# A change to a kernel

A Trainium2 kernel in raw Bass. Each change is traced through the code before it is run; then its result is given, and at the end why.

## The inputs

From the reference program:

~~~python
D_MODEL = 1024
BATCH = 1
SEQ = 512
DEPTH = 1
N_MEM = 256
RMS_EPS = 1e-6
GN_EPS = 1e-5
ATT_HEADS = 8
ATT_HEAD_DIM = 64
ATT_WIDTH = ATT_HEADS * ATT_HEAD_DIM
ROT_DIM = ATT_HEAD_DIM // 4
ROPE_THETA = 500000.0
DILATED_PATTERNS = ((128, 1), (512, 4), (2048, 16))
RET_HEADS = 4
RET_HEAD_DIM = 128
RET_WIDTH = RET_HEADS * RET_HEAD_DIM
RET_CHUNK = 128
RET_ROPE_THETA = 10000.0
MIX_WIDTH = ATT_WIDTH + RET_WIDTH
IN_PROJ_WIDTH = 3 * ATT_WIDTH + 4 * RET_WIDTH
XATT_HEADS = 4
XATT_HEAD_DIM = D_MODEL // XATT_HEADS
FFN_HIDDEN = -(-(8 * D_MODEL) // (3 * 256)) * 256
DEPTH_2 = 2
HEAD_DIM = 64
LRU_WIDTH = D_MODEL // 2
LRU_BLOCKS = LRU_WIDTH // HEAD_DIM
SB_HEADS = D_MODEL // 256
FOX_HEADS = D_MODEL // 256
SB_WIDTH = SB_HEADS * HEAD_DIM
FOX_WIDTH = FOX_HEADS * HEAD_DIM
D_MIX = LRU_WIDTH + SB_WIDTH + FOX_WIDTH
CONV_WIDTH = 4
LRU_C = 8.0
D_FF = 2816
Q_BLOCK = 128
N_SUB = 3
EPS = 1e-6
N_IN = sum(SPLIT_SIZES)
_drawn_inputs = setup_inputs
def setup_inputs(seed=0):
    out = dict(first_inputs(seed))
    for name, value in second_inputs(seed + 1).items():
        if name != "x":
            out[name + "_2"] = value
    return out
def setup_inputs(seed=0):
    import zlib
    import numpy as np
    out = dict(_drawn_inputs(seed))
    spreads = {}
    factors = {'b_ada_2': 2.966,
     'b_fgate_2': 47.184,
     'conv_b_2': 5.288,
     'b_rgate_2': 63.413,
     'b_igate_2': 24.999,
     'g_qk_2': 5.613}
    for name, (base, spread) in spreads.items():
        noise = np.random.default_rng([zlib.crc32(name.encode()), seed]).standard_normal(out[name].shape)
        drawn = base * np.exp(spread * noise) if base else spread * noise
        out[name] = __import__('jax').numpy.asarray(drawn.astype(out[name].dtype))
    for name, factor in factors.items():
        out[name] = (out[name] * factor).astype(out[name].dtype)
    return out
~~~

## The kernel

This version passes the check below. Parts that the changes do not touch are left out, as marked.

~~~python
from collections import deque
from contextlib import ExitStack
import numpy as np
import concourse.bass as bass
from concourse import mybir
F32 = mybir.dt.float32
F32R = mybir.dt.float32r
ALU = mybir.AluOpType
ACT = mybir.ActivationFunctionType
AX = mybir.AxisListType
D = 1024
S = 512
KT = 8
TT = 4
NMEM = 256
FF = 2816
HALF = 11
# ... lines 18 to 20 left out
C_ID, C_TRI, C_NT, C_NONE, C_SADD, C_CADD, C_SMUL, C_PA, C_PR, C_SEL, C_ONE = (
    0, 128, 640, 768, 896, 1024, 1152, 1280, 1408, 1536, 1538)
CB_W = 1540
# ... lines 24 to 50 left out
    for at, dim, theta, width in ((0, 16, 500000.0, 64), (2, 128, 10000.0, 128)):
# ... lines 52 to 69 left out
def op_transpose(e, *a, **k):
# ... lines 71 to 73 left out
def op_tensor_tensor(e, *a, **k):
    return e.tensor_tensor(*a, **k)
def op_tensor_scalar(e, *a, **k):
    return e.tensor_scalar(*a, **k)
def op_scalar_tensor_tensor(e, *a, **k):
    return e.scalar_tensor_tensor(*a, **k)
def op_tensor_tensor_scan(e, *a, **k):
    return e.tensor_tensor_scan(*a, **k)
def op_tensor_tensor_reduce(e, *a, **k):
    return e.tensor_tensor_reduce(*a, **k)
def op_tensor_reduce(e, *a, **k):
    return e.tensor_reduce(*a, **k)
def op_tensor_copy(e, *a, **k):
    return e.tensor_copy(*a, **k)
def op_reciprocal(e, *a, **k):
# ... lines 89 to 94 stand in the diff
    def __init__(self):
        self.todo = {e: [] for e in ("sp", "pe", "act", "dve", "pool")}
        self.count = {}
        self.clock = dict.fromkeys(("sp", "pe", "act", "dve", "pool", "dma"), 0.0)
        self.done = {}
    @staticmethod
# ... lines 101 to 106 stand in the diff
            return max(n, 64) * (4 if args[1].dtype == F32 else 1) / 2400
        if op is op_transpose:
            return 0.06
        if engine == "act":
            return 0.19 + n / 1200
        if op is op_reciprocal:
            n *= 6
        elif op is op_tensor_tensor_scan:
            n *= 2
        return 0.07 + n / 960
    def put(self, engine, op, after, sem, by, args, kw):
        flat = []
        stack = list(after)
        while stack:
# ... lines 121 to 123 left out
            elif t is not None:
                flat.append(t)
        if sem is not None:
            self.count[sem] = self.count.get(sem, 0) + by
        self.todo[engine].append((op, args, kw, flat, sem, by))
        unit = "dma" if op is op_dma_start else engine
        start = max([self.clock[unit]] + [self.done.get(t, 0.0) + 0.1 for t in flat])
        self.clock[unit] = start + self.price(engine, op, args, kw)
        if sem is not None:
            self.done[(sem, self.count[sem])] = self.clock[unit] + (2.0 if unit == "dma" else 0.0)
        return (sem, self.count[sem]) if sem is not None else None
    def pe(self, op, after, *args, mark=False, **kw):
# ... lines 136 to 141 stand in the diff
        return self.put("pool", op, after, "pool", 1, args, kw)
    def dma(self, sem, op, after, *args, engine="sp", **kw):
        return self.put(engine, op, after, sem, 16, args, kw)
    def when(self, need):
        if need is None:
            return 0.0
        if isinstance(need, list):
            return max([0.0] + [self.when(x) for x in need])
        return self.done.get(need, 0.0) + 0.1
    def last(self, *engines):
        return [(e, self.count[e]) for e in engines if self.count.get(e)]
    def run(self, name, engine, sems):
        seen = {}
        for op, args, kw, after, sem, by in self.todo[name]:
            need = {}
            for s, v in after:
                need[s] = max(need.get(s, 0), v)
            for s in sorted(need):
                if seen.get(s, 0) < need[s]:
                    engine.wait_ge(sems[s], need[s])
                    seen[s] = need[s]
            ins = op(engine, *args, **kw)
            if sem is not None:
                ins.then_inc(sems[sem], by)
def build(nc, I, out):
    Q = Queues()
    base = (nc.sbuf_base + 127) // 128 * 128
    TB = 2048
    def at(name, off_bytes, shape, dt=F32):
        return nc.alloc_sbuf_tensor_at(name, shape, dt, offset=base + off_bytes)
    X = at("X", 0, [128, KT, S])
    HH = at("HH", 8 * TB, [128, KT, S], F32R)
    HL = at("HL", 16 * TB, [128, KT, S], F32R)
    NS, NW, SLAB = 3, 3, 2048
    WS = at("WS", 24 * TB, [128, NS, SLAB])
    WH = at("WH", 36 * TB, [128, NW, SLAB], F32R)
    WL = at("WL", 48 * TB, [128, NW, SLAB], F32R)
# ... lines 179 to 184 left out
    CB = const("CB", [128, CB_W])
    ACC = const("ACC", [128, 512])
    PC = const("PC", [128, 340])
# ... lines 188 to 190 left out
    NSM = 6
    SD = const("SD", [128, NSM, 16])
    RC = const("RC", [128, NSM, 16])
    CC = const("CC", [128, 8])
    CS = const("CS", [128, 8])
    EPS = const("EPS", [128, 4])
    SM = const("SM", [128, 4, 4])
    LAM = const("LAM", [128, 4, 4])
    FG = const("FG", [128, 6, 16])
    BF = const("BF", [128, 4])
    R0 = 66
    def region(name, t, shape, dt=F32):
        n = 4 * int(np.prod(shape[1:]))
        assert (R0 + t) * TB + n <= 103 * TB
        return at(name, int((R0 + t) * TB), shape, dt)
    SQ = region("SQ", 33, [128, 2, S])
    TM = region("TM", 35, [128, 2, S])
# ... lines 208 to 220 left out
    MH = region("MH", 0, [128, KT, NMEM], F32R)
    ML = region("ML", 4, [128, KT, NMEM], F32R)
# ... lines 223 to 229 left out
    GH = region("GH", 0, [128, HALF, S], F32R)
    GL = region("GL", 11, [128, HALF, S], F32R)
    Y1 = region("Y1", 22, [128, KT, S])
    SG = region("SG", 30, [128, 2, S])
    FXQ = region("FXQ", 0, [128, 2, S])
    FXK = region("FXK", 2, [128, 2, S])
    FXV = region("FXV", 4, [128, TT, 256])
    SBQ = region("SBQ", 6, [128, 2, S])
    SBK = region("SBK", 8, [128, 2, S])
    SBV = region("SBV", 10, [128, TT, 256])
    LA = region("LA", 12, [128, 4, S])
# ... lines 241 to 255 stand in the diff
    ring = deque([0, 1, 2, 3])
    held = set()
    def take(hold=False):
        b = next(x for x in ring if x not in held)
        ring.remove(b)
        ring.append(b)
        if hold:
            held.add(b)
        return b
    def let_go(b, tok):
        free[b] = tok
        held.discard(b)
    ident = CB[:, C_ID:C_ID + 128]
    def f(ap):
        return ap.bitcast(F32)
    def mm(out_, l, r, start, stop, *after, mark=False, skip=False):
        return Q.pe(op_matmul, (*after,), out_, l, r, start=start, stop=stop, skip_group_check=skip, mark=mark)
# ... lines 273 to 279 left out
    class Task:
# ... lines 281 to 284 left out
        def step(self):
            try:
                self.need = next(self.gen)
                self.steps += 1
            except StopIteration:
                self.over = True
    class Window:
        def __init__(self, gens, width, gate=None):
# ... lines 293 to 304 left out
        def step(self):
            best = min(self.options(), key=lambda x: x[0])
            t = best[1]
            if t is None:
                t = Task(self.rest.popleft())
                self.live.append(t)
                self.begun += 1
            t.step()
            if t.over:
                self.live.remove(t)
            self.over = not self.rest and not self.live
    chains = {}
    def chain(name, work):
        chains.setdefault(name, deque()).append(work if isinstance(work, Window) else Task(work))
    def best():
        for c in chains.values():
            while c and c[0].over:
                c.popleft()
        live = [(c[0].at(), n) for n, c in chains.items() if c]
        return min(live) if live else (None, None)
    def pump(most=3):
        for _ in range(most):
# ... lines 327 to 333 left out
    def drain(*names):
        while True:
            at_, name = best()
            if name is None or (names and not any(chains.get(n) for n in names)):
                return
            assert at_ < BLOCKED
            chains[name][0].step()
    def run(gen):
        for _ in gen:
            pump()
    items = []
    def w_cols(w, c0, n, kt=KT):
        v = w.rearrange("(k p) c -> p k c", p=128)
        items.append(("w", v[:, 0:kt, c0:c0 + n], (kt, n)))
# ... lines 348 to 361 left out
    def plan():
        w_in = I["w_in"][0]
        for c in range(14):
            w_cols(w_in, c * 256, 256)
        for c in range(4):
            w_cols(I["w_out"][0], c * 256, 256)
        for c in range(8):
            w_cols(I["w_kv_mem"][0], c * 256, 256)
        for c in range(4):
            w_cols(I["w_q_mem"][0], c * 256, 256)
        for c in range(4):
            w_cols(I["w_o_mem"][0], c * 256, 256)
        plan_ffn(I["w_gate_up"][0], I["w_down"][0])
# ... lines 375 to 382 stand in the diff
            plan_ffn(I["w_ffn_up_2"][l, 1], I["w_ffn_down_2"][l, 1])
    plan()
    weights = items
    items = []
    ada = []
    for l in range(2):
        v = I["w_ada_2"][l].rearrange("(p k) n -> p k n", k=8)
        for n in range(18):
            for kh in range(2):
                ada.append(("ada", v[:, 4 * kh:4 * kh + 4, n * 512:(n + 1) * 512], (l, n, kh)))
# ... lines 393 to 407 left out
    def emit_dma():
# ... lines 409 to 412 left out
        kind, src, dims = order[i]
# ... lines 414 to 440 left out
        yield [x[2] for x in pend]
        flush_ada()
    def emit_use():
        i = pos["use"]
        pos["use"] += 1
        kind, src, dims = order[i]
# ... lines 447 to 462 left out
        else:
# ... lines 464 to 467 left out
            hi = Q.act(op_activation, (ws_in[s], wh_free[h],), WH[:, h, 0:n], WS[:, s, 0:n], ACT.Copy)
            lo = Q.dve(op_tensor_tensor, (ws_in[s], hi, wh_free[h],), WL[:, h, 0:n], WS[:, s, 0:n], f(WH[:, h, 0:n]), ALU.subtract)
# ... lines 470 to 475 left out
    def next_slab():
# ... lines 477 to 482 left out
        kind, _, dims = weights[i]
        h = i % NW
        n = int(np.prod(dims))
        if kind == "w2":
            vh = WH[:, h, 0:n].rearrange("p (k t c) -> p k t c", k=dims[0], t=2)
            vl = WL[:, h, 0:n].rearrange("p (k t c) -> p k t c", k=dims[0], t=2)
        else:
            vh = WH[:, h, 0:n].rearrange("p (k c) -> p k c", k=dims[0])
            vl = WL[:, h, 0:n].rearrange("p (k c) -> p k c", k=dims[0])
        return i, vh, vl, ready[i]
    def done_slab(i, tok):
        wh_free[i % NW] = tok
    def mm3_w(out_, wh, wl, xh, xl, start, stop, *after, mark=False, skip=False):
        mm(out_, wh, xh, start, False, *after, skip=skip)
        mm(out_, wh, xl, False, False, skip=skip)
        return mm(out_, wl, xh, False, stop, mark=mark, skip=skip)
    def mm3_x(out_, xh, xl, wh, wl, start, stop, *after, mark=False):
# ... lines 500 to 512 stand in the diff
            if last:
                let_go(banks[m], evac(m0 + m, PB[banks[m]][:, 0:ntok], t))
                done_slab(i, t)
            if c % unit == unit - 1:
                yield
    def proj_tm(ntok, xh, xl, xt, evac):
        i, vh, vl, wt = next_slab()
        for b2 in range(ntok // 2):
            b = take(True)
            for u in range(2):
                j = 2 * b2 + u
                for k in range(KT):
                    t = mm3_x(PB[b][:, u * 256:(u + 1) * 256], xh[:, k, j * 128:(j + 1) * 128],
                              xl[:, k, j * 128:(j + 1) * 128], vh[:, k, :], vl[:, k, :],
                              k == 0, k == KT - 1, wt, xt[k], free[b] if k == 0 and u == 0 else None,
                              mark=(k == KT - 1))
# ... lines 529 to 532 left out
    small = [0]
    def stat(tile, b, sel, ng, first, tok, col=0, ntok=TT, last=True):
        for j in range(ntok):
            t = mm(PB[b][:, col + j * ng:col + (j + 1) * ng], tile[:, j * 128:(j + 1) * 128], sel,
                   first and j == 0, last and j == ntok - 1, tok, cb_in,
                   free[b] if first and j == 0 else None, mark=(j == ntok - 1), skip=True)
        return t
    def root(b, n, scale, eps, tok):
        s = small[0] % NSM
        small[0] += 1
        a = Q.act(op_activation, (tok, eps_tok, Q.last("dve"),), SD[:, s, 0:n], PB[b][:, 0:n], ACT.Sqrt, bias=EPS[:, eps:eps + 1],
                                         scale=scale)
        free[b] = a
        r = Q.dve(op_reciprocal, (a, Q.last("pe"),), RC[:, s, 0:n], SD[:, s, 0:n])
        return s, r
    def spread(b, s, ng, tok, ntok=TT):
        w = 128 // ng
        for j in range(ntok):
            for g in range(ng):
                c = j * ng + g
                t = mm(PB[b][g * w:(g + 1) * w, j * 128:(j + 1) * 128], RC[:, s, c:c + 1].to_broadcast([128, w]),
                       ident, True, True, tok, free[b] if j == 0 else None,
                       mark=(j == ntok - 1 and g == ng - 1))
        return t
    one = CB[:, C_ONE:C_ONE + 1]
    x_tok = [None] * KT
    sq_free = [None, None]
    h_tok = [None] * KT
    sqn = [0]
    def square(src, tok):
        i = sqn[0] % 2
        sqn[0] += 1
        t = Q.act(op_activation, (tok, sq_free[i],), SQ[:, i, :], src, ACT.Square)
        return i, t
# ... lines 567 to 575 left out
        sq_free[i] = u
# ... lines 577 to 594 left out
    def rms_h(tok, a_col, s_col, par, sb=6, rb=5):
        s, r = root(sb, TT, 1.0 / D, 0, tok)
        yield r
        rt = spread(rb, s, 1, r)
        yield from make_h(a_col, s_col, rb, rt, par)
    def split_into(k, src, tok):
        hi = Q.act(op_activation, (tok,), HH[:, k, :], src, ACT.Copy)
        lo = Q.dve(op_tensor_tensor, (tok, hi,), HL[:, k, :], src, f(HH[:, k, :]), ALU.subtract)
        h_tok[k] = [hi, lo]
# ... lines 604 to 623 left out
    P2 = {}
# ... lines 625 to 644 left out
    for _ in range(NS):
# ... lines 646 to 648 left out
    eps_tok = Q.dve(op_memset, (), EPS[:, 2:3], 1.0)
# ... lines 650 to 659 left out
        st = add_stat(i, t, 6, m == 0, m == KT - 1)
    widths = [(0, 0, 64), (1, 64, 66), (2, 130, 66), (3, 196, 72), (4, 268, 72)]
    b = 4
    for tl, c0, w in widths:
        t = Q.pe(op_transpose, (pr_tok, z_tok, cb_in, free[4],), PB[4][:, 0:128], PR[:, tl, :], ident, mark=True)
        pc_tok = free[4] = Q.dve(op_tensor_copy, (t,), PC[:, c0:c0 + w], PB[4][:, 0:w])
    cs_tok = Q.act(op_activation, (cc_in,), CS[:, :], CC[:, :], ACT.Silu)
    def col(c):
        return PC[:, c:c + 1]
# ... lines 669 to 671 left out
    drain()
    rp = {}
# ... lines 674 to 701 left out
    def tm_out(dst, c, key):
        def evac(b2, ps, t):
            tk = Q.act(op_activation, (t,), dst[:, 2 * b2:2 * b2 + 2, c * 256:(c + 1) * 256], ps, ACT.Copy)
            rp[key, c, b2] = tk
            return tk
        return evac
    for c in range(2):
        run(proj_tm(TT, HH, HL, h_tok, tm_out(AV, c, "av")))
    pump(3)
    sm_free = [None] * 4
    def soft_attention(items, score, n_of, ss, pt, finish, ptb, shift=0):
        ssf = [None] * len(ss)
        ptf = [None] * len(pt)
        over = set()
# ... lines 716 to 728 stand in the diff
        return [item(it, h, i) for it, (h, i) in enumerate(items)]
    def norm_rows(sstile, sm, n, tok):
        r = Q.dve(op_reciprocal, (tok,), sm[:, 3:4], sm[:, 2:3])
        return Q.dve(op_tensor_scalar, (tok, r,), sstile[:, 0:n], sstile[:, 0:n], sm[:, 3:4], None, ALU.mult)
    def dil_score(h, i, sb, sst, sm, f1):
        n = 128 * (i + 1)
        po, m = 64 * (h % 2), h // 2
        t = mm(PB[sb][:, 0:n], AQ[po:po + 64, m, i * 128:(i + 1) * 128], AK[po:po + 64, m, 0:n], True, True,
               rp["aq", m], rp["ak", m], free[sb], mark=True)
        a = Q.dve(op_tensor_tensor_reduce, (t, msk_in, f1), out=sst[:, 0:n], in0=PB[sb][:, 0:n], in1=MSK[:, 512 - n:512], scale=0.125, scalar=-3e38,
            op0=ALU.add, op1=ALU.max, accum_out=sm[:, 0:1])
        free[sb] = a
        g = Q.dve(op_tensor_scalar, (a,), sm[:, 1:2], sm[:, 0:1], -1.0, None, ALU.mult)
        x = Q.act(op_activation, (g,), sst[:, 0:n], sst[:, 0:n], ACT.Exp, bias=sm[:, 1:2],
                                         accum_out=sm[:, 2:3])
        return norm_rows(sst, sm, n, x)
    an = {}
    def att_norm(m, src, gain, key, dst=None):
        i, t = square(src[:, m, :], an[key, m])
        yield t
        u = stat(SQ[:, i, :], 6, CB[:, C_SEL:C_SEL + 2], 2, True, t)
        sq_free[i] = u
        s, r = root(6, 2 * TT, 1.0 / 64, 0, u)
        yield r
        rt = spread(6, s, 2, r)
        an[key, m] = free[6] = Q.dve(op_scalar_tensor_tensor, (rt, t, pc_tok, Q.last("dve"),), out=src[:, m, :], in0=src[:, m, :], scalar=gain, in1=PB[6][:, :], op0=ALU.mult, op1=ALU.mult)
        yield
    def head_pair_finish(v, vkeys, dst, key):
        def finish(h, i, ptt, tok, blocks):
            po, m = 64 * (h % 2), h // 2
            for j in range(blocks):
                t = mm(PB[7][po:po + 64, i * 128:(i + 1) * 128], v[:, j, h * 64:(h + 1) * 64],
                       ptt[:, j * 128:(j + 1) * 128], j == 0, j == blocks - 1, tok,
                       [rp[k] for k in vkeys(h)], free[7] if h % 2 == 0 and i == TT - 1 else None,
                       mark=(j == blocks - 1))
            if h % 2 == 1 and i == 0:
                an[key, m] = free[7] = Q.act(op_activation, (t,), dst[:, m, :], PB[7][:, :], ACT.Copy)
            return t
        return finish
# ... lines 768 to 778 left out
    drain("rope")
# ... lines 780 to 791 left out
        ssf = [None, None]
# ... lines 793 to 815 left out
        free[6] = c
        yield c
        rt = spread(6, s, 1, c)
# ... lines 819 to 822 left out
        sq_free[i] = u
        s, r = root(6, TT, 1.0 / 128, 1, u)
        yield r
        rt = spread(6, s, 1, r)
# ... lines 827 to 839 left out
        run(proj_fm(2, HH, HL, h_tok, rg_out, False, m0=2 * c))
# ... lines 841 to 843 left out
    drain()
# ... lines 845 to 857 left out
        rt = spread(5, s, 1, r)
        last = None
# ... lines 860 to 884 left out
        sq_free[0] = sq_free[1] = t
# ... lines 886 to 908 left out
    drain()
# ... lines 910 to 920 left out
        run(proj_fm(2, MH, ML, mem_tok, km_out, False, ntok=NMEM, m0=2 * c))
    for c in range(4):
        run(proj_tm(2, MH, ML, mem_tok, vm_out(c)))
    drain()
# ... lines 925 to 936 left out
        free[sb] = x
# ... lines 938 to 956 left out
    drain()
# ... lines 958 to 966 left out
    drain()
    chain("s", post(Y, "post_mem_g", gcol("pre_ffn_g"), None, pc_tok, sqs))
    drain()
# ... lines 970 to 1039 left out
    drain()
    flush_ada()
    def mod_cols(l):
        g0 = P2["g_norm", l]
# ... lines 1044 to 1054 left out
    def s2(l, j):
# ... lines 1056 to 1058 left out
    def x_add(j, toks):
        def evac(m, ps, t, whole=True):
            x_tok[m] = Q.dve(op_scalar_tensor_tensor, (t, x_tok[m]), out=X[:, m, :], in0=ps, scalar=g2(j)(m),
                             in1=X[:, m, :], op0=ALU.mult, op1=ALU.add)
            if whole:
                toks.append(x_tok[m])
            return x_tok[m]
        return evac
    def ffn2(j, want):
        sqs, xt = [], []
        ev = x_add(j, xt)
        if want:
            chain("w", watch(lambda m: X[:, m, :], xt, sqs, 4))
        run(ffn(lambda half, m, ps, t: ev(m, ps, t, whole=half == 1)))
        drain()
        return sqs
    mt = mod_cols(0)
    chain("s", post(Y1, "post_ffn_g", a2(0), s2(0, 0), mt, sqs))
# ... lines 1077 to 1137 stand in the diff
            def evac(b2, ps, t):
# ... lines 1139 to 1171 stand in the diff
            lx[m] = Q.act(op_activation, (t, w_done,), LA[:, m, :], ps, ACT.Copy)
            return lx[m]
        def conv(m):
            t = Q.act(op_activation, (lx[m], w_done, pc_tok), LB[:, m, :], LA[:, m, :], ACT.Identity,
                      bias=col(cbias + m), scale=col(cw + 12 + m))
            for s_ in range(1, 4):
                t = Q.dve(op_scalar_tensor_tensor, (t,), out=LB[:, m, s_:S], in0=LA[:, m, 0:S - s_],
                          scalar=col(cw + (3 - s_) * 4 + m), in1=LB[:, m, s_:S], op0=ALU.mult, op1=ALU.add)
            lx["u", m] = t
        def lru():
# ... lines 1182 to 1187 stand in the diff
                    bk = take()
                    t = mm(PB[bk][:, :], BD[:, g, m, :], LB[:, m, :], True, True, bd_in, bz, lx["u", m],
                           free[bk], mark=True)
                    lx[g, m] = free[bk] = Q.act(op_activation, (t, w_done), dst[:, m, :], PB[bk][:, :], ACT.Sigmoid,
                                                bias=col(P2[bias, l] + m))
            gates.append(Q.last("pe"))
# ... lines 1194 to 1204 stand in the diff
                lx["m", m] = Q.dve(op_scalar_tensor_tensor, (a_, lx["t", m]), out=LA[:, m, :], in0=LA[:, m, :],
                                   scalar=1.0, in1=LC[:, m, :], op0=ALU.add, op1=ALU.mult)
                if m % 2:
                    yield None
            for m in range(4):
                lx["r", m] = Q.act(op_activation, (lx["m", m],), LA[:, m, :], LA[:, m, :], ACT.Sqrt)
            yield None
            for m in range(4):
# ... lines 1213 to 1218 stand in the diff
            st_free, w_free, sp_free = [None, None], [None, None], [None]
            spt = {}
# ... lines 1221 to 1237 stand in the diff
                                      CB[:, C_SMUL:C_SMUL + 128], ALU.mult)
                yield v
                mm(PB[bk][:, 0:128], ident, CB[:, C_SADD:C_SADD + 128], False, False, v, skip=True)
                t = mm(PB[bk][:, 0:n], CB[:, C_NT:C_NT + 128], SP[:, o:o + n], False, j == 3, v,
                       mark=(j == 3), skip=True)
                for j2 in range(j + 1, TT):
                    n2 = S - 128 * j2
# ... lines 1245 to 1314 stand in the diff
        if l:
            mt = mod_cols(1)
            chain("s", rms_h(sqs[-1], a2(0), s2(1, 0), mt))
            drain()
        sqs = ffn2(0, True)
        chain("s", rms_h(sqs[-1], a2(1), s2(l, 1), mt))
        drain()
        sqs = mixer2(l)
        chain("s", rms_h(sqs[-1], a2(2), s2(l, 2), mt))
        drain()
        sqs = ffn2(2, l == 0)
    for j in range(TT):
# ... lines 1327 to 1340 left out
    with ExitStack() as ctx:
        sems = {name: ctx.enter_context(nc.semaphore("s_" + name)) for name in Q.count}
        block = ctx.enter_context(nc.Block())
        @block.sync
        def _(e):
            Q.run("sp", e, sems)
            e.wait_ge(sems["out"], out_tok[1])
        @block.gpsimd
        def _(e):
            Q.run("pool", e, sems)
        @block.scalar
        def _(e):
            Q.run("act", e, sems)
        @block.vector
        def _(e):
            Q.run("dve", e, sems)
        @block.tensor
        def _(e):
            Q.run("pe", e, sems)
# ... lines 1360 to 1379 left out
~~~

## The check

Each version is built for the chip and then run in the instruction-level simulator with its race detector on. The run must end, and the outputs must be finite and agree with the reference within bounds. A version can fail by a data race, a semaphore race, a deadlock, NaN or inf, wrong values, a read of memory that it has not written, or a refusal by the build. The simulator fills memory that was never written with NaN and refuses most reads of bytes that still belong to an earlier tile.

## Change 1, to the kernel above

~~~diff
--- before.py
+++ after.py
@@ -89,6 +89,8 @@
     return e.reciprocal(*a, **k)
 def op_memset(e, *a, **k):
     return e.memset(*a, **k)
+def op_preload(e, name):
+    return e.preload_act_table_set(name)
 def op_dma_start(e, *a, **k):
     return e.dma_start(*a, **k)
 class Queues:
@@ -101,6 +103,8 @@
     def price(engine, op, args, kw):
         if op is op_dma_start:
             return int(np.prod(args[0].shape)) * 4 / 350e3
+        if op is op_preload:
+            return 1.3
         out = kw["out"] if "out" in kw else args[0]
         n = int(np.prod(out.shape[1:]))
         if op is op_matmul:
@@ -136,6 +140,8 @@
         return self.put("pe", op, after, "pe" if mark else None, 1, args, kw)
     def act(self, op, after, *args, **kw):
         return self.put("act", op, after, "act", 1, args, kw)
+    def table(self, name):
+        self.put("act", op_preload, (), None, 0, (name,), {})
     def dve(self, op, after, *args, **kw):
         return self.put("dve", op, after, "dve", 1, args, kw)
     def pool(self, op, after, *args, **kw):
@@ -241,15 +247,16 @@
     LB = region("LB", 16, [128, 4, S])
     LC = region("LC", 20, [128, 4, S])
     FB = region("FB", 24, [128, 4, S])
-    LD = region("LD", 24, [128, 4, S])
+    LD = region("LD", 6, [128, 4, S])
     BD = region("BD", 10, [128, 2, 4, 128])
     FS = region("FS", 28, [128, 2, S])
     FS2 = region("FS2", 32, [128, S])[:, :]
     FP = region("FP", 30, [128, 2, S])
-    SP = region("SP", 28, [128, 1408])
-    ST = region("ST", 2, [128, 2, S])
-    SW = region("SW", 4, [128, 2, S])
-    LG = region("LG", 12, [128, 4, S])
+    SP = region("SP", 12, [128, 1408])
+    ST = region("ST", 15, [128, 2, S])
+    SW = region("SW", 17, [128, 2, S])
+    LG = region("LG", 24, [128, 4, S])
+    FF4 = region("FF4", 28, [128, 4, S])
     OT = region("OT", 0, [128, TT, D])
     PB = [nc.alloc_psum_tensor(f"PB{i}", [128, 512], F32) for i in range(8)]
     free = {b: None for b in range(8)}
@@ -375,8 +382,10 @@
         for l in range(2):
             plan_ffn(I["w_ffn_up_2"][l, 0], I["w_ffn_down_2"][l, 0])
             w2 = I["w_in_2"][l]
+            w_cols(w2, 0, 256)
+            w_cols(w2, 256, 256)
             w_cols(w2, 2560, 4)
-            for c0 in (1792, 2048, 2304, 0, 256, 1024, 1280, 1536, 512, 768):
+            for c0 in (1792, 2048, 2304, 1024, 1280, 1536, 512, 768):
                 w_cols(w2, c0, 256)
             for c in range(4):
                 w_cols(I["w_out_2"][l], c * 256, 256)
@@ -500,13 +509,13 @@
         mm(out_, xh, wh, start, False, *after)
         mm(out_, xh, wl, False, False)
         return mm(out_, xl, wh, False, stop, mark=mark)
-    def proj_fm(ntile, xh, xl, xt, evac, kouter, ntok=S, m0=0, unit=2):
+    def proj_fm(ntile, xh, xl, xt, evac, kouter, ntok=S, m0=0, unit=2, ks=tuple(range(KT))):
         i, vh, vl, wt = next_slab()
         banks = [take(True) for _ in range(ntile)]
-        seq = [(k, m) for k in range(KT) for m in range(ntile)] if kouter else \
-              [(k, m) for m in range(ntile) for k in range(KT)]
+        seq = [(k, m) for k in ks for m in range(ntile)] if kouter else \
+              [(k, m) for m in range(ntile) for k in ks]
         for c, (k, m) in enumerate(seq):
-            first, last = k == 0, k == KT - 1
+            first, last = k == ks[0], k == ks[-1]
             t = mm3_w(PB[banks[m]][:, 0:ntok], vh[:, k, m * 128:(m + 1) * 128],
                       vl[:, k, m * 128:(m + 1) * 128], xh[:, k, 0:ntok], xl[:, k, 0:ntok], first, last,
                       wt, xt[k], free[banks[m]] if first else None, mark=last)
@@ -716,13 +725,14 @@
         def item(it, h, i):
             a, p, sm = it % len(ss), it % len(pt), it % 4
             n = n_of(i)
-            tok = score(h, i, 4 + it % 2 if ptb != 5 else 4, ss[a], SM[:, sm, :], ssf[a])
+            tok = score(h, i, 4 + it % 2 if ptb == 6 else 4, ss[a], SM[:, sm, :], ssf[a])
             yield [tok, lambda: it < len(pt) or it - len(pt) in over]
+            tb = take() if ptb is None else ptb
             for j in range(n // 128):
-                t = Q.pe(op_transpose, (tok, free[ptb] if j == 0 else None), PB[ptb][:, j * 128:(j + 1) * 128],
+                t = Q.pe(op_transpose, (tok, free[tb] if j == 0 else None), PB[tb][:, j * 128:(j + 1) * 128],
                          ss[a][:, j * 128:(j + 1) * 128], ident, mark=(j == n // 128 - 1))
             ssf[a] = t
-            c = free[ptb] = Q.act(op_activation, (t, ptf[p]), pt[p][:, 0:n], PB[ptb][:, 0:n], ACT.Copy)
+            c = free[tb] = Q.act(op_activation, (t, ptf[p]), pt[p][:, 0:n], PB[tb][:, 0:n], ACT.Copy)
             yield c
             ptf[p] = finish(h, i, pt[p], c, n // 128)
             over.add(it)
@@ -1077,61 +1087,65 @@
     drain()
     def mixer2(l):
         hdone = []
+        an.clear()
+        rp.clear()
         w_done = Q.last("pe", "act", "dve")
-        c8 = LAM[:, 3, :]
         lam = P2["lru_lambda_2", l]
-        t = Q.act(op_activation, (pc_tok, w_done,), LAM[:, 0, :], PC[:, lam:lam + 4], ACT.Abs)
-        t = Q.act(op_activation, (t,), LAM[:, 0, :], LAM[:, 0, :], ACT.Exp, scale=-1.0)
-        t = Q.act(op_activation, (t, eps_tok,), LAM[:, 0, :], LAM[:, 0, :], ACT.Ln, bias=EPS[:, 2:3])
-        u = Q.dve(op_tensor_scalar, (w_done,), LAM[:, 1, :], PC[:, lam:lam + 4], -1.0, 0.0, ALU.mult, ALU.max)
-        u = Q.dve(op_tensor_tensor, (t, u,), LAM[:, 2, :], LAM[:, 1, :], LAM[:, 0, :], ALU.add)
-        u = Q.dve(op_tensor_scalar, (u,), LAM[:, 3, :], LAM[:, 2, :], 8.0, None, ALU.mult)
-        c8t = Q.dve(op_tensor_scalar, (u,), LAM[:, 1, :], LAM[:, 3, :], -1.0, None, ALU.mult)
+        ring.remove(3)
+        lamt = []
+        def lam_consts():
+            t = Q.act(op_activation, (pc_tok, w_done,), LAM[:, 0, :], PC[:, lam:lam + 4], ACT.Abs)
+            t = Q.act(op_activation, (t,), LAM[:, 0, :], LAM[:, 0, :], ACT.Exp, scale=-1.0)
+            t = Q.act(op_activation, (t, eps_tok,), LAM[:, 0, :], LAM[:, 0, :], ACT.Ln, bias=EPS[:, 2:3])
+            u = Q.dve(op_tensor_scalar, (w_done,), LAM[:, 1, :], PC[:, lam:lam + 4], -1.0, 0.0, ALU.mult, ALU.max)
+            u = Q.dve(op_tensor_tensor, (t, u,), LAM[:, 2, :], LAM[:, 1, :], LAM[:, 0, :], ALU.add)
+            u = Q.dve(op_tensor_scalar, (u,), LAM[:, 3, :], LAM[:, 2, :], 8.0, None, ALU.mult)
+            lamt.append(Q.dve(op_tensor_scalar, (u,), LAM[:, 1, :], LAM[:, 3, :], -1.0, None, ALU.mult))
         bz = Q.pool(op_memset, (w_done,), BD[:, :, :, :], 0.0)
         for g, nm in ((0, "w_rgate_2"), (1, "w_igate_2")):
             v = I[nm][l].rearrange("(m u) i j -> u i m j", u=2)
             for u2 in range(2):
                 bd_in = Q.dma("bd", op_dma_start, (bz,), BD[64 * u2:64 * u2 + 64, g, :, 64 * u2:64 * u2 + 64], v[u2], engine="act")
-        bf_in = Q.dma("bf", op_dma_start, (w_done,), BF[:, :], I["b_fgate_2"][l:l + 1, :].to_broadcast([128, 4]), engine="act")
-        i, vh, vl, wt = next_slab()
-        b = take()
-        for j in range(TT):
+        bf_in = Q.dma("bf", op_dma_start, (w_done,), BF[0:4, 0:1], I["b_fgate_2"][l:l + 1, :].rearrange("o h -> h o"), engine="act")
+        fx = {}
+        def fgate_logits():
+            i, vh, vl, wt = next_slab()
+            b = take(True)
             for k in range(KT):
-                t = mm3_x(PB[b][:, 4 * j:4 * j + 4], HH[:, k, j * 128:(j + 1) * 128],
-                          HL[:, k, j * 128:(j + 1) * 128], vh[:, k, :], vl[:, k, :], k == 0, k == KT - 1,
-                          wt, h_tok[k], free[b] if j == 0 and k == 0 else None, mark=(k == KT - 1))
-        done_slab(i, t)
-        t = Q.dve(op_tensor_tensor, (t, bf_in, w_done,), FG[:, 0, :].rearrange("p (j h) -> p j h", h=4), PB[b][:, 0:16].rearrange("p (j h) -> p j h", h=4),
-            BF[:, :].unsqueeze(1).to_broadcast([128, 4, 4]), ALU.add)
-        free[b] = t
-        t1 = Q.act(op_activation, (t, w_done,), FG[:, 1, :], FG[:, 0, :], ACT.Abs)
-        t1 = Q.act(op_activation, (t1,), FG[:, 1, :], FG[:, 1, :], ACT.Exp, scale=-1.0)
-        t1 = Q.act(op_activation, (t1,), FG[:, 1, :], FG[:, 1, :], ACT.Ln, bias=EPS[:, 2:3])
-        t2 = Q.dve(op_tensor_scalar, (t,), FG[:, 2, :], FG[:, 0, :], 0.0, None, ALU.min)
-        lf = Q.dve(op_tensor_tensor, (t1, t2,), FG[:, 3, :], FG[:, 2, :], FG[:, 1, :], ALU.subtract)
-        nf = Q.dve(op_tensor_scalar, (lf,), FG[:, 4, :], FG[:, 3, :], -1.0, None, ALU.mult)
-        fx = {}
+                t = mm3_w(PB[b][0:4, :], vh[:, k, :], vl[:, k, :], HH[:, k, :], HL[:, k, :], k == 0, k == KT - 1,
+                          wt, h_tok[k], free[b] if k == 0 else None, mark=(k == KT - 1))
+                if k % 2:
+                    yield
+            done_slab(i, t)
+            g, e, lf, F_ = (FF4[0:4, n, :] for n in range(4))
+            t = Q.act(op_activation, (t, bf_in, w_done), g, PB[b][0:4, :], ACT.Identity, bias=BF[0:4, 0:1])
+            let_go(b, t)
+            u = Q.act(op_activation, (t,), e, g, ACT.Abs)
+            u = Q.act(op_activation, (u,), e, e, ACT.Exp, scale=-1.0)
+            u = Q.act(op_activation, (u,), e, e, ACT.Ln, bias=EPS[0:4, 2:3])
+            u = Q.dve(op_scalar_tensor_tensor, (u, t), out=lf, in0=g, scalar=0.0, in1=e, op0=ALU.min,
+                      op1=ALU.subtract)
+            fx["F"] = Q.dve(op_tensor_tensor_scan, (u,), F_, lf, lf, 0.0, ALU.add, ALU.min)
         def fgates():
-            yield [lf, nf]
-            for i_ in range(TT):
-                for jj in range(i_ + 1):
-                    l_ = CB[:, C_TRI:C_TRI + 128] if jj == i_ else CB[:, C_TRI + 128:C_TRI + 256]
-                    t = mm(PB[4][:, 4 * i_:4 * i_ + 4], l_, FG[:, 3, 4 * jj:4 * jj + 4], jj == 0, jj == i_,
-                           lf, free[4] if i_ == 0 else None, mark=(i_ == TT - 1 and jj == i_))
+            yield [lambda: "F" in fx]
+            yield fx["F"]
+            F_ = FF4[0:4, 3, :]
+            for j in range(TT):
+                t = Q.pe(op_transpose, (fx["F"], free[4] if j == 0 else None), PB[4][:, 4 * j:4 * j + 4],
+                         F_[:, j * 128:(j + 1) * 128], CB[0:4, C_ID:C_ID + 4], mark=(j == TT - 1))
             fx["q"] = free[4] = Q.act(op_activation, (t,), FG[:, 5, :], PB[4][:, 0:16], ACT.Copy)
             for h in range(4):
                 bk = 4 + (h + 1) % 2
-                for jj in range(TT):
-                    n = S - 128 * jj
-                    t = mm(PB[bk][:, jj * 128:S], FG[:, 4, 4 * jj + h:4 * jj + h + 1].to_broadcast([128, 128]),
-                           CB[:, C_TRI:C_TRI + n], jj == 0, jj == TT - 1, nf, free[bk] if jj == 0 else None,
-                           mark=(jj == TT - 1))
-                fx["k", h] = free[bk] = Q.act(op_activation, (t, w_done,), FB[:, h, :], PB[bk][:, :], ACT.Copy)
+                t = mm(PB[bk][:, :], CB[0:4, C_ID + h:C_ID + h + 1].to_broadcast([4, 128]), F_, True, True,
+                       fx["F"], free[bk], mark=True)
+                fx["k", h] = free[bk] = Q.act(op_activation, (t, w_done,), FB[:, h, :], PB[bk][:, :], ACT.Copy,
+                                              scale=-1.0)
                 yield None
+            fx["gates"] = t
         chain("s", fgates())
-        def fm_out(dst, key, scale=1.0):
+        def fm_out(dst, key, scale=1.0, more=()):
             def evac(m, ps, t):
-                an[key, m] = Q.act(op_activation, (t, w_done,), dst[:, m, :], ps, ACT.Copy, scale=scale)
+                an[key, m] = Q.act(op_activation, (t, w_done, list(more)), dst[:, m, :], ps, ACT.Copy, scale=scale)
                 return an[key, m]
             return evac
         def tm_out1(dst, key, *more):
@@ -1139,33 +1153,50 @@
                 rp[key, b2] = Q.act(op_activation, (t, w_done, list(more)), dst[:, 2 * b2:2 * b2 + 2, :], ps, ACT.Copy)
                 return rp[key, b2]
             return evac
-        run(proj_fm(2, HH, HL, h_tok, fm_out(FXQ, "fq"), False))
-        run(proj_fm(2, HH, HL, h_tok, fm_out(FXK, "fk"), False))
-        gq = P2["g_qk", l]
-        for m in range(2):
-            chain("s", att_norm(m, FXQ, col(gq), "fq"))
-            chain("s", att_norm(m, FXK, col(gq + 1), "fk"))
-        run(proj_tm(TT, HH, HL, h_tok, tm_out1(FXV, "fv")))
+        def fx_norm():
+            gq = P2["g_qk", l]
+            tiles = [(FXQ, "fq", 0, gq), (FXK, "fk", 0, gq + 1), (FXQ, "fq", 1, gq), (FXK, "fk", 1, gq + 1)]
+            for n, (src, key, m, _) in enumerate(tiles):
+                yield lambda key=key, m=m: (key, m) in an
+                i, t = square(src[:, m, :], an[key, m])
+                yield t
+                u = stat(SQ[:, i, :], 6, CB[:, C_SEL:C_SEL + 2], 2, n == 0, t, col=8 * n, last=n == 3)
+                sq_free[i] = u
+            yield lambda: ("r", 3) in lx
+            sd = FG[:, 0:2, :].rearrange("p a b -> p (a b)")
+            rc = FG[:, 2:4, :].rearrange("p a b -> p (a b)")
+            a_ = free[6] = Q.act(op_activation, (u, eps_tok, w_done), sd, PB[6][:, 0:32], ACT.Sqrt,
+                                 bias=EPS[:, 0:1], scale=1.0 / 64)
+            r = Q.dve(op_reciprocal, (a_,), rc, sd)
+            yield r
+            for n, (src, key, m, g) in enumerate(tiles):
+                bk = (6, 5)[n % 2]
+                for j in range(TT):
+                    for u2 in range(2):
+                        c = 8 * n + 2 * j + u2
+                        t = mm(PB[bk][u2 * 64:(u2 + 1) * 64, j * 128:(j + 1) * 128],
+                               FG[:, 2 + c // 16, c % 16:c % 16 + 1].to_broadcast([128, 64]), ident, True, True, r,
+                               free[bk] if j == 0 else None, mark=(j == TT - 1 and u2 == 1))
+                an[key, m] = free[bk] = Q.dve(op_scalar_tensor_tensor, (t, pc_tok, u), out=src[:, m, :],
+                                              in0=src[:, m, :], scalar=col(g), in1=PB[bk][:, :], op0=ALU.mult,
+                                              op1=ALU.mult)
+                an["n", key, m] = True
+                yield None
         def fox_score(h, i, sb, sst, sm, f1):
             n = 128 * (i + 1)
             po, m = 64 * (h % 2), h // 2
             mm(PB[sb][:, 0:n], FXQ[po:po + 64, m, i * 128:(i + 1) * 128], FXK[po:po + 64, m, 0:n], True, False,
                an["fq", m], an["fk", m], free[sb])
             t = mm(PB[sb][:, n - 128:n], ident, CB[:, C_CADD:C_CADD + 128], False, True, mark=True)
-            a = Q.dve(op_scalar_tensor_tensor, (t, fx["k", h], f1,), out=sst[:, 0:n], in0=PB[sb][:, 0:n], scalar=0.125, in1=FB[:, h, 0:n], op0=ALU.mult,
-                op1=ALU.add)
+            a = Q.dve(op_tensor_tensor_reduce, (t, fx["k", h], fx["gates"], f1), out=sst[:, 0:n], in0=PB[sb][:, 0:n],
+                      in1=FB[:, h, 0:n], scale=0.125, scalar=-3e38, op0=ALU.add, op1=ALU.max, accum_out=sm[:, 0:1])
             free[sb] = a
-            a = Q.dve(op_tensor_scalar, (a, fx["q"],), sst[:, 0:n], sst[:, 0:n], FG[:, 5, 4 * i + h:4 * i + h + 1], None,
-                                                ALU.add)
-            a = Q.dve(op_tensor_reduce, (a,), sm[:, 0:1], sst[:, 0:n], AX.X, ALU.max)
-            g = Q.dve(op_tensor_scalar, (a,), sm[:, 1:2], sm[:, 0:1], -1.0, None, ALU.mult)
+            fq = FG[:, 5, 4 * i + h:4 * i + h + 1]
+            g = Q.dve(op_tensor_tensor, (a, fx["q"]), sm[:, 3:4], sm[:, 0:1], fq, ALU.add)
+            g = Q.dve(op_tensor_tensor, (g,), sm[:, 1:2], fq, sm[:, 3:4], ALU.subtract)
             x = Q.act(op_activation, (g,), sst[:, 0:n], sst[:, 0:n], ACT.Exp, bias=sm[:, 1:2],
                                              accum_out=sm[:, 2:3])
             return norm_rows(sst, sm, n, x)
-        chain("s", Window(soft_attention(
-            [(h, i) for h in range(4) for i in (3, 2, 1, 0)], fox_score, lambda i: 128 * (i + 1),
-            [FS[:, 0, :], FS[:, 1, :], FS2], [FP[:, 0, :], FP[:, 1, :]],
-            head_pair_finish(FXV, lambda h: [("fv", 0), ("fv", 1)], FXQ, "fo"), 6), 3))
         cw, cbias = P2["conv_w", l], P2["conv_b_2", l]
         lx = {}
         def lx_out(m, ps, t):
@@ -1182,6 +1213,7 @@
             for m in range(4):
                 yield lambda m=m: m in lx
                 conv(m)
+                yield None
             for g, dst, bias in ((0, LC, "b_rgate_2"), (1, LA, "b_igate_2")):
                 yield lx["u", 3]
                 for m in range(4):
@@ -1194,11 +1226,10 @@
             for m in range(4):
                 lx["iu", m] = Q.dve(op_tensor_tensor, (lx[1, m], gates[0]), LB[:, m, :], LB[:, m, :], LA[:, m, :],
                                     ALU.mult)
-            yield lambda: bool(fox_done)
             for m in range(4):
-                lx["a", m] = Q.act(op_activation, (lx[0, m], fox_done[0], c8t), LD[:, m, :], LC[:, m, :], ACT.Exp,
+                lx["a", m] = Q.act(op_activation, (lx[0, m], w_done, lamt), LD[:, m, :], LC[:, m, :], ACT.Exp,
                                    scale=LAM[:, 1, m:m + 1])
-                lx["t", m] = Q.act(op_activation, (lx["a", m], c8t), LC[:, m, :], LC[:, m, :], ACT.Tanh,
+                lx["t", m] = Q.act(op_activation, (lx["a", m], lamt), LC[:, m, :], LC[:, m, :], ACT.Tanh,
                                    scale=LAM[:, 3, m:m + 1])
                 a_ = Q.dve(op_tensor_tensor, (lx["a", m], lx["iu", m]), LA[:, m, :], LD[:, m, :], LD[:, m, :],
                            ALU.mult)
@@ -1213,6 +1244,8 @@
                 t = Q.dve(op_tensor_tensor, (lx["r", m],), LB[:, m, :], LB[:, m, :], LA[:, m, :], ALU.mult)
                 lx["h", m] = Q.dve(op_tensor_tensor_scan, (t, lx["t", m]), LC[:, m, :], LD[:, m, :], LB[:, m, :],
                                    0.0, ALU.mult, ALU.add)
+                if m == 3:
+                    lru_done.append(lx["h", 3])
                 yield None
         def sb_items():
             offs = {3: 1152, 2: 896, 1: 512, 0: 0}
@@ -1221,17 +1254,17 @@
             def item(it, h, j):
                 po, m = 64 * (h % 2), h // 2
                 n = S - 128 * j
-                bk = 4 + it % 2
+                bk = (3, 5)[it % 2]
                 def off(j_):
                     return 1280 if j_ == 3 and h % 2 else offs[j_]
                 o = off(j)
                 t = mm(PB[bk][:, 0:n], SBK[po:po + 64, m, j * 128:(j + 1) * 128], SBQ[po:po + 64, m, j * 128:S],
                        True, True, an["sq", m], an["sk", m], free[bk], mark=True)
                 st = ST[:, it % 2, 0:n]
-                u = Q.act(op_activation, (t, st_free[it % 2], fox_done[0]), st, PB[bk][:, 0:n], ACT.Abs)
+                u = Q.act(op_activation, (t, st_free[it % 2], lru_done), st, PB[bk][:, 0:n], ACT.Abs)
                 u = Q.act(op_activation, (u,), st, st, ACT.Exp, scale=-1.0)
                 u = Q.act(op_activation, (u,), st, st, ACT.Ln, bias=EPS[:, 2:3])
-                v = Q.dve(op_scalar_tensor_tensor, (u, sp_free[0], fox_done[0]), out=SP[:, o:o + n],
+                v = Q.dve(op_scalar_tensor_tensor, (u, sp_free[0], lru_done), out=SP[:, o:o + n],
                           in0=PB[bk][:, 0:n], scalar=0.0, in1=st, op0=ALU.max, op1=ALU.add)
                 st_free[it % 2] = v
                 spt[h, j] = v = Q.dve(op_tensor_tensor, (v,), SP[:, o:o + 128], SP[:, o:o + 128],
@@ -1245,70 +1278,106 @@
                     o2 = off(j2)
                     t = mm(PB[bk][:, n - n2:n], CB[:, C_NONE:C_NONE + 128], SP[:, o2:o2 + n2], False, j2 == 3,
                            spt[h, j2], mark=(j2 == 3), skip=True)
-                w = free[bk] = Q.act(op_activation, (t, w_free[it % 2], fox_done[0]), SW[:, it % 2, 0:n],
+                w = free[bk] = Q.act(op_activation, (t, w_free[it % 2], lru_done), SW[:, it % 2, 0:n],
                                      PB[bk][:, 0:n], ACT.Exp)
                 if j == 0:
                     sp_free[0] = t
                 yield w
-                p = mm(PB[7][po:po + 64, j * 128:S], SBV[:, j, h * 64:(h + 1) * 64], SW[:, it % 2, 0:n], j == 3,
-                       j == 0, w, rp["sv", 0], rp["sv", 1], free[7] if h % 2 == 0 and j == 3 else None, mark=True,
+                p = mm(PB[6][po:po + 64, j * 128:S], SBV[:, j, h * 64:(h + 1) * 64], SW[:, it % 2, 0:n], j == 3,
+                       j == 0, w, rp["sv", 0], rp["sv", 1], free[6] if h % 2 == 0 and j == 3 else None, mark=True,
                        skip=True)
                 w_free[it % 2] = p
                 if h % 2 and j == 0:
-                    an["so", m] = free[7] = Q.act(op_activation, (p,), SBQ[:, m, :], PB[7][:, :], ACT.Copy)
+                    an["so", m] = free[6] = Q.act(op_activation, (p,), SBQ[:, m, :], PB[6][:, :], ACT.Copy)
             return [item(4 * h + 3 - j, h, j) for h in range(4) for j in (3, 2, 1, 0)]
-        def width_norm(src, n, gain, key, k0):
-            for m in range(n):
-                i_, t = square(src[:, m, :], an[key, m])
-                yield t
-                u = stat(SQ[:, i_, :], 6, one, 1, m == 0, t, last=m == n - 1)
-                sq_free[i_] = u
-            s_, r = root(6, TT, 1.0 / (128 * n), 0, u)
-            yield r
-            rt = spread(6, s_, 1, r)
-            for m in range(n):
-                i_ = m % 2
-                t = Q.dve(op_scalar_tensor_tensor, (rt, an[key, m], pc_tok,), out=TM[:, i_, :], in0=src[:, m, :], scalar=gain(m), in1=PB[6][:, :], op0=ALU.mult,
-                    op1=ALU.mult)
-                hi = Q.act(op_activation, (t, hdone,), HH[:, k0 + m, :], TM[:, i_, :], ACT.Copy)
-                lo = Q.dve(op_tensor_tensor, (hi, t, hdone,), HL[:, k0 + m, :], TM[:, i_, :], f(HH[:, k0 + m, :]), ALU.subtract)
-                h_tok[k0 + m] = [hi, lo]
-                yield None
-            free[6] = t
-        gates, fox_done = [], []
+        gates, lru_done = [], []
+        def lg_out(m, ps, t):
+            lx["g", m] = Q.act(op_activation, (t, fox_done), LG[:, m, :], ps, ACT.Copy)
+            return lx["g", m]
+        def tail():
+            gm = P2["g_mix", l]
+            parts = [(LC, 4, 0, 0, "ly"), (FXQ, 2, 6, 6, "fo"), (SBQ, 2, 4, 4, "so")]
+            for m in range(4):
+                g = Q.act(op_activation, (lx["g", m],), LG[:, m, :], LG[:, m, :], ACT.Gelu_apprx_tanh)
+                an["ly", m] = Q.dve(op_tensor_tensor, (lx["h", m], g), LC[:, m, :], LC[:, m, :], LG[:, m, :],
+                                    ALU.mult)
+            for n, (src, width, _, _, key) in enumerate(parts):
+                for m in range(width):
+                    i_, t = square(src[:, m, :], an[key, m])
+                    u = stat(SQ[:, i_, :], 6, one, 1, n == 0 and m == 0, t, col=4 * n, last=n == 2 and m == 1)
+                    sq_free[i_] = u
+            s = small[0] % NSM
+            small[0] += 1
+            for c0, c1, width in ((0, 4, 4), (4, 12, 2)):
+                a_ = Q.act(op_activation, (u, eps_tok, Q.last("dve")), SD[:, s, c0:c1], PB[6][:, c0:c1], ACT.Sqrt,
+                           bias=EPS[:, 0:1], scale=1.0 / (128 * width))
+            free[6] = a_
+            r = Q.dve(op_reciprocal, (a_, Q.last("pe")), RC[:, s, 0:12], SD[:, s, 0:12])
+            spr = []
+            for n in range(3):
+                bk = (7, 5, 4)[n]
+                for j in range(TT):
+                    t = mm(PB[bk][:, j * 128:(j + 1) * 128],
+                           RC[:, s, 4 * n + j:4 * n + j + 1].to_broadcast([128, 128]), ident, True, True, r,
+                           free[bk] if j == 0 else None, mark=(j == TT - 1))
+                spr.append((bk, t))
+            c = 0
+            for (src, width, g0, k0, key), (bk, rt) in zip(parts, spr):
+                for m in range(width):
+                    i_ = c % 2
+                    c += 1
+                    t = Q.dve(op_scalar_tensor_tensor, (rt, an[key, m], pc_tok, Q.last("act") if c == 1 else None),
+                              out=TM[:, i_, :],
+                              in0=src[:, m, :], scalar=col(gm + g0 + m), in1=PB[bk][:, :], op0=ALU.mult, op1=ALU.mult)
+                    hi = Q.act(op_activation, (t, hdone,), HH[:, k0 + m, :], TM[:, i_, :], ACT.Copy)
+                    lo = Q.dve(op_tensor_tensor, (hi, t, hdone,), HL[:, k0 + m, :], TM[:, i_, :],
+                               f(HH[:, k0 + m, :]), ALU.subtract)
+                    h_tok[k0 + m] = [hi, lo]
+                free[bk] = t
+            yield None
+        chain("l", lru())
+        run(proj_fm(2, HH, HL, h_tok, lx_out, True))
+        run(proj_fm(2, HH, HL, h_tok, lx_out, False, m0=2))
+        Q.table("natural_log_exp_and_others")
+        lam_consts()
+        run(fgate_logits())
+        chain("s", fx_norm())
+        run(proj_fm(2, HH, HL, h_tok, fm_out(FXQ, "fq"), False))
+        run(proj_fm(2, HH, HL, h_tok, fm_out(FXK, "fk"), False))
+        run(proj_tm(TT, HH, HL, h_tok, tm_out1(FXV, "fv")))
+        while not lru_done:
+            chains["l"][0].step()
+        while ("n", "fk", 1) not in an:
+            chains["s"][0].step()
+            best()
+        Q.table("natural_log_exp_and_others")
+        fox_done = []
         def fox_end():
             fox_done.append(Q.last("pe", "act", "dve"))
             yield None
+        chain("s", Window(soft_attention(
+            [(h, i) for h in range(4) for i in (3, 2, 1, 0)], fox_score, lambda i: 128 * (i + 1),
+            [FS[:, 0, :], FS[:, 1, :], FS2], [FP[:, 0, :], FP[:, 1, :]],
+            head_pair_finish(FXV, lambda h: [("fv", 0), ("fv", 1)], FXQ, "fo"), None), 3))
         chain("s", fox_end())
-        chain("l", lru())
-        for c in range(2):
-            run(proj_fm(2, HH, HL, h_tok, lx_out, False, m0=2 * c))
-        run(proj_fm(2, HH, HL, h_tok, fm_out(SBQ, "sq", 0.125), False))
-        run(proj_fm(2, HH, HL, h_tok, fm_out(SBK, "sk"), False))
-        while not gates:
-            chains["l"][0].step()
+        run(proj_fm(2, HH, HL, h_tok, fm_out(SBQ, "sq", 0.125, lru_done), False))
+        run(proj_fm(2, HH, HL, h_tok, fm_out(SBK, "sk", 1.0, lru_done), False))
         run(proj_tm(TT, HH, HL, h_tok, tm_out1(SBV, "sv", gates)))
-        drain("s")
-        chain("s", Window(sb_items(), 2))
-        drain("l")
-        def lg_out(m, ps, t):
-            lx["g", m] = Q.act(op_activation, (t, lx["r", 3], lx["h", 3]), LG[:, m, :], ps, ACT.Gelu_apprx_tanh)
-            an["ly", m] = Q.dve(op_tensor_tensor, (lx["h", m], lx["g", m]), LC[:, m, :], LC[:, m, :], LG[:, m, :],
-                                ALU.mult)
-            return lx["g", m]
+        chain("b", Window(sb_items(), 2))
+        while not fox_done:
+            chains["s"][0].step()
+            best()
         for c in range(2):
             run(proj_fm(2, HH, HL, h_tok, lg_out, False, m0=2 * c))
         hdone.extend(Q.last("pe"))
-        gm = P2["g_mix", l]
-        chain("s2", width_norm(LC, 4, lambda m: col(gm + m), "ly", 0))
-        chain("s2", width_norm(FXQ, 2, lambda m: col(gm + 6 + m), "fo", 6))
         drain()
-        chain("s", width_norm(SBQ, 2, lambda m: col(gm + 4 + m), "so", 4))
+        chain("s", tail())
         drain()
+        ring.append(3)
         sqs, xt = [], []
         chain("w", watch(lambda m: X[:, m, :], xt, sqs))
         for c in range(4):
-            run(proj_fm(2, HH, HL, h_tok, x_add(1, xt), c == 0, m0=2 * c))
+            run(proj_fm(2, HH, HL, h_tok, x_add(1, xt), c == 0, m0=2 * c, ks=(0, 1, 2, 3, 6, 7, 4, 5)))
         drain()
         return sqs
     for l in range(2):
~~~

### Trace

1. The diff, hunk by hunk.
- `op_preload`, a price of 1.3 and `Q.table`: an ACT instruction with no semaphore.
- Regions in 2 KiB units: LD 6-10, SP 12-14.75, ST 15-17, SW 17-19, LG 24-28, new FF4 28-32.
- `plan`: columns 0 and 256 come first, then 2560.
- `proj_fm`: a k order `ks`.
- `soft_attention`: score bank 4 unless `ptb == 6`; transpose bank from `take()` when `ptb` is None.
- `mixer2` start: `an`/`rp` cleared, bank 3 out of the ring, `lam_consts`, BF as [4,1], head-major gate logits with a scan, a new `fgates`.
- `fx_norm` replaces four `att_norm`; `fox_score` uses `tensor_tensor_reduce`.
- `lru`: no wait on fox, `lru_done` added. `sb_items`: banks (3,5) and 6. `tail` replaces `width_norm`; the schedule is reordered.

2. Weight order. The plan gives 0, 256, 2560, 1792, 2048, 2304, 1024, 1280, 1536, 512, 768. The code consumes lx, lx, fgate, fq, fk, fv, sq, sk, sv, lg, lg. These match. With `ks=(0,1,2,3,6,7,4,5)`, start falls on k=0 and stop on k=5, once each.

3. Gate logits. `mm3_w(PB[b][0:4, :], ...)` gives [4,512] over k=0..7 in a held bank. ACT adds the bias `BF[0:4, 0:1]` after `bf_in`. Then lf = min(g,0) - ln(1+exp(-|g|)), which is at most 0. The scan computes min(lf+state, lf); with state ≤ 0 that is the running sum, first value lf[0]. The transpose of `F_[:, 128j:128j+128]` with a 4x4 identity lands in columns 4j..4j+3, so column 4i+h holds head h, as `fq` reads it. The one-hot column broadcast to [4,128] copies row h to all partitions, and `scale=-1.0` makes FB = -F. All operands start at partition 0.

4. Does FF4 collide with FS and FP? FF4 rows 0 and 1 are FS; rows 2 and 3 are FP. The first FS write waits `fx["gates"]`, the last marked matmul that reads `F_`; MATMULs complete in program order by the Trainium skill's TensorE page, so the transposes are finished too. FP is written only after transposes of such a score. Closed.

5. Is LAM read before it is written? `lru` is chained before `lam_consts()`, and an empty `lamt` would drop a wait. `lx[3]` appears at c=15 of the second projection, followed by one `pump(3)`. Step one emits conv(3), step two reaches `yield lx["u", 3]`, step three at most the g=0 gates before the g=1 yield. The LD stage is further on, and `lam_consts()` is called next. The later ACT reads wait `lamt`, whose token follows both LAM rows.

6. LD over SBQ and SBK. LD writes wait `w_done`. SBQ and SBK evacuations carry `lru_done`, the token of the last scan; the LD readers are DVE instructions at or before it. `while not lru_done` makes the list full before those projections. SP, ST and SW over LA and LB also wait `lru_done`. PE's gate reads of LB precede the sigmoids that feed that DVE chain. SBV over BD waits `gates`.

7. Bank ownership. Ring banks are 0, 1, 2; a projection holds two, so `take()` always finds one, and a fox item emits its transposes and the copy that sets `free[tb]` without a yield. Fox otherwise has 4 and 7; stick-breaking has 3, 5 and 6. `fgates` uses 4 and 5, `fx_norm` 6 and 5, both on chain "s" and forced finished by `while ("n", "fk", 1) not in an`. Every first write waits its `free`. Bank 3 returns after the drain.

8. `fx_norm`. Columns are 8n+2j+u, 0 to 31. Only n=0, j=0 has start; that clears the bank's bits, so later columns overwrite, as the Trainium skill's PSUM page states. The reciprocal fills FG rows 2 and 3, indexed `2 + c // 16`, correctly. The in-place DVE write waits spread `t` and stat `u`; `u` follows all four ACT squares. Sqrt waits `w_done` for the old FG readers. Row 5 (`fx["q"]`) is untouched.

9. Could the host loops stick? `an.clear()` removes layer 0's keys, so layer 1 cannot pass the lambdas early. In `while ("n","fk",1)`, the lru has passed `("r",3)` and both fq and fk exist. A finished `fgates` stepped again raises StopIteration harmlessly, and `best()` pops it. Fox items have their predecessors in the same Window. Every token waited on was emitted earlier, so no cycle of semaphores can form.

10. `fox_score`. The row maximum of s/8 - F_k goes to sm[0]; the bias is fq - (max+fq), equal to -max up to rounding, and a common factor cancels in `norm_rows`. The F_q term is constant along a row and cancels too. This needs scale to multiply in0 before the add. `dil_score` writes scale 0.125 with the same ops for a score and a mask; the MSK values are left out, and the Trainium skill does not say how scale applies. That point stays open, with nothing printed against it. The DVE steps each wait the former, and sm[3] is reused only after its read.

11. `tail`. LG over FB waits `fox_done`, taken after the fox Window. Stat columns are 0-3, 4-7, 8-11 in bank 6, one start, with Sqrt scales 1/512 and 1/256. The gains 0, 6, 4 and k0 0, 6, 4 agree with the removed calls. Spread banks 7, 5, 4 wait `free`. The third TM write follows the DVE `lo` that waited the first ACT copy. HH and HL writes wait `hdone`, taken after the last projection from the old HH.

12. The preload. `price` returns before it reads an output, and with sem None no increment is attached. `natural_log_exp_and_others` is a shipped set on the ScalarE page. Whether the builder accepts the call is not printed.

13. Weighing. No unordered access or wrong index was found. The riskiest new access is LD on SBQ/SBK, closed by `lru_done` in `fm_out`. The residual doubts are the scale convention of the fused reduce and the preload call. The forecast is a pass.

Verdict before the run: it passes the check (chance of passing: 80 in 100).

### Result

The version passed the check.

## Why change 1 passed

A near version read memory that it had not written, or went out of bounds:

~~~text
RuntimeError: Attempt to read data for sbuf tensor FXK_99 (id: 56) accessed memory that's potentially conflicting with
  - GH_94 (line 177, 
~~~

From that version to this one:

~~~diff
--- before.py
+++ after.py
@@ -1088,4 +1088,6 @@
     def mixer2(l):
         hdone = []
+        an.clear()
+        rp.clear()
         w_done = Q.last("pe", "act", "dve")
         lam = P2["lru_lambda_2", l]
~~~

`an` is shared by both layers. The new `fx_norm` uses it as a gate: `yield lambda key=key, m=m: (key, m) in an`. It is chained before `run(proj_fm(2, HH, HL, h_tok, fm_out(FXQ, "fq"), False))` and the FXK projection, so only that membership test delays its instructions until `fm_out` has emitted this layer's evacuations.

In layer 1, without `an.clear()`, the keys `("fq", 0)` to `("fk", 1)` still exist from layer 0. The gates open at once, and `square(src[:, m, :], an[key, m])` waits on an old token that is already met. The ACT read can then stand before the evacuation that writes FXK.

The near version differs only by the two `clear()` lines. Its message reports a read of `FXK_99` conflicting with `GH_94`. FXK lies at units 2 to 4 and GH at 0 to 11, so the bytes still belonged to the feed-forward tile. The message names the tensors but not the instruction; the read is likely the square in `fx_norm`.

The stale `("n", "fk", 1)` would also satisfy `while ("n", "fk", 1) not in an` early. `rp` is used for tokens, not for a membership gate in the printed lines, so `an.clear()` is the deciding line. The rule comes from the code and the message.

The trace in hindsight. The forecast was right. Step 9 decided it: `an.clear()` removes layer 0's keys, so the lambdas cannot pass early in layer 1. It did not follow that to FXK over GH, and step 13 ranked LD over SBQ and SBK as the riskiest access instead. The recounts hold: the `fx_norm` statistics at columns 0 to 31, FF4 rows 0 and 1 on FS and 2 and 3 on FP, `lx[3]` at c=15. Steps 10 and 12 rested on unprinted facts, the scale convention with the MSK values and the builder's view of the preload. The pass settles the preload call for the build and the simulator: the call is accepted; the outputs stay within bounds with the scale as written, but that does not settle the scale convention. It says nothing of the chip.

To carry over. When a change makes a scheduling generator wait on a key's presence in a dictionary that outlives one layer, check that the dictionary is emptied before the next layer, and trace which bytes a stale key would let be read.
